# A change to a kernel

A Trainium2 kernel in raw Bass. Each change is traced through the code before it is run; then its result is given, and at the end why.

## The inputs

From the reference program:

~~~python
D_MODEL = 1024
BATCH = 1
SEQ = 512
DEPTH = 2
DEC_BATCH = 8
DEC_SEQ = 8
PAST_LEN = 256
PAGE_SIZE = 128
N_MIXERS = 2
N_A_LAYERS = (DEPTH + 1) // 2
N_B_LAYERS = DEPTH // 2
A_HEADS = 8
A_KDIM = 128
A_VDIM = 256
A_QK_WIDTH = A_HEADS * A_KDIM
A_V_WIDTH = A_HEADS * A_VDIM
A_CHUNK = 32
B_GROUPS = ((128, 1), (512, 4), (2048, 16))
B_HEADS_PER_GROUP = 4
B_HEAD_DIM = 128
B_N_HEADS = len(B_GROUPS) * B_HEADS_PER_GROUP
B_WIDTH = B_N_HEADS * B_HEAD_DIM
B_QBLOCK = 128
ROPE_THETA = 10000.0
EPS = 1e-6
kernel_name = 'hgrn2_dilated_swa_adaln_decode_step'
_drawn_inputs = setup_inputs
def setup_inputs(seed: int = 0) -> dict:
    key = jax.random.key(seed)
    ks = jax.random.split(key, 24)
    nrm = jax.random.normal
    f32 = jnp.float32
    Hg, hd = B_HEADS_PER_GROUP, B_HEAD_DIM
    return {
        'x_prompt': nrm(ks[0], (BATCH, SEQ, D_MODEL), f32),
        'x_sample': nrm(ks[1], (DEC_BATCH, DEC_SEQ, D_MODEL), f32),
        'state_hgrn': 0.5 * nrm(ks[2], (N_A_LAYERS, DEC_BATCH, A_HEADS, A_KDIM, A_VDIM), f32),
        'cache_kv_w128': nrm(ks[3], (N_B_LAYERS, DEC_BATCH, min(128, PAST_LEN), 2, Hg, hd), f32),
        'cache_kv_w512': nrm(ks[4], (N_B_LAYERS, DEC_BATCH, min(512, PAST_LEN), 2, Hg, hd), f32),
        'cache_kv_w2048': nrm(ks[5], (N_B_LAYERS, DEC_BATCH, min(2048, PAST_LEN), 2, Hg, hd), f32),
        'c_prompt': nrm(ks[6], (BATCH, D_MODEL), f32),
        'c_sample': nrm(ks[7], (DEC_BATCH, D_MODEL), f32),
        'norm_w': 1.0 + 0.01 * nrm(ks[8], (DEPTH, D_MODEL), f32),
        'ada_w': 0.5 * D_MODEL ** -0.5 * nrm(ks[9], (DEPTH, D_MODEL, 3 * D_MODEL), f32),
        'ada_b': 0.01 * nrm(ks[10], (DEPTH, 3 * D_MODEL), f32),
        'a_lower_bounds': 0.1 * nrm(ks[11], (DEPTH, A_QK_WIDTH), f32),
        'a_w_in': D_MODEL ** -0.5 * nrm(ks[12], (N_A_LAYERS, D_MODEL, 2 * A_QK_WIDTH + 2 * A_V_WIDTH), f32),
        'a_b_f': 0.1 * nrm(ks[13], (N_A_LAYERS, A_QK_WIDTH), f32),
        'a_g_norm_w': 1.0 + 0.01 * nrm(ks[14], (N_A_LAYERS, A_VDIM), f32),
        'a_w_out': A_V_WIDTH ** -0.5 * nrm(ks[15], (N_A_LAYERS, A_V_WIDTH, D_MODEL), f32),
        'b_w_in': D_MODEL ** -0.5 * nrm(ks[16], (N_B_LAYERS, D_MODEL, 4 * B_WIDTH), f32),
        'b_q_norm_w': 1.0 + 0.01 * nrm(ks[17], (N_B_LAYERS, B_HEAD_DIM), f32),
        'b_k_norm_w': 1.0 + 0.01 * nrm(ks[18], (N_B_LAYERS, B_HEAD_DIM), f32),
        'b_w_out': B_WIDTH ** -0.5 * nrm(ks[19], (N_B_LAYERS, B_WIDTH, D_MODEL), f32),
    }
def setup_inputs(seed=0):
    import zlib
    import numpy as np
    out = dict(_drawn_inputs(seed))
    spreads = {}
    factors = {'cache_kv_w128': 5.913,
     'cache_kv_w512': 8.0,
     'cache_kv_w2048': 8.0,
     'norm_w': 5.781,
     'a_g_norm_w': 8.0,
     'b_q_norm_w': 8.0,
     'b_k_norm_w': 8.0,
     'a_b_f': 3.167}
    for name, (base, spread) in spreads.items():
        noise = np.random.default_rng([zlib.crc32(name.encode()), seed]).standard_normal(out[name].shape)
        drawn = base * np.exp(spread * noise) if base else spread * noise
        out[name] = __import__('jax').numpy.asarray(drawn.astype(out[name].dtype))
    for name, factor in factors.items():
        out[name] = (out[name] * factor).astype(out[name].dtype)
    return out
~~~

## The kernel

This version passes the check below. Parts that the changes do not touch are left out, as marked.

~~~python
from contextlib import ExitStack
import numpy as np
import concourse.bass as bass
from concourse import mybir
F32 = mybir.dt.float32
F32R = mybir.dt.float32r
U8 = mybir.dt.uint8
ALU = mybir.AluOpType
ACT = mybir.ActivationFunctionType
AX_X = mybir.AxisListType.X
P = 128
D = 1024
KD = D // P
TP = 512
DB, DS = 8, 8
TS = DB * DS
T = TP + TS
# ... lines 18 to 20 left out
NC_ = DB + 1
# ... lines 22 to 31 left out
BH, BHD = 12, 128
# ... lines 33 to 38 left out
RAWS = 3
SPLITS = 3
KVS = 5
# ... lines 42 to 94 left out
        self.eng, self.sem, self.n = eng, sem, 0
# ... lines 96 to 99 left out
def program(nc, I, O):
    with ExitStack() as ctx:
        def sb(name, shape, dt=F32, stack=ctx):
            return stack.enter_context(nc.sbuf_tensor(name, shape, dt))
        def sem(name):
            return ctx.enter_context(nc.semaphore(name))
        def in_place(name, shape):
            stack = ExitStack()
            low = sb(name + "_low", shape, F32R, stack=stack)
# ... lines 109 to 111 left out
        raw = sb("raw", [P, RAWS, HALF])
# ... lines 113 to 115 left out
        h_hi = sb("h_hi", [P, KD, T + TS], F32R)
        h_lo = sb("h_lo", [P, KD, T], F32R)
        h_flat = [h[:].rearrange("p k t -> p (k t)") for h in (h_hi, h_lo)]
        oz_low = in_place("oz", [P, 2 * AH, T])
        oz = sb("oz", [P, 2 * AH, T])
# ... lines 121 to 123 left out
        ada = sb("ada", [P, 2, 3 * KD, NC_])
        PARAMS = (("ada_b", 2 * 3 * KD), ("norm_w", 2 * KD), ("a_lower_bounds", 2 * AH), ("a_b_f", AH), ("a_g_norm_w", 2))
        NPAR = sum(n for _, n in PARAMS)
        params = sb("params", [P, NPAR])
        lb = sb("lb", [P, 2, AH])
        at_par = lambda i: params[:, sum(n for _, n in PARAMS[:i]):sum(n for _, n in PARAMS[:i + 1])]
# ... lines 130 to 133 left out
        amp = sb("amp", [P, KD, NC_])
# ... lines 135 to 138 left out
        ada_t0 = X[:, 3, 0:16 * NC_].rearrange("p (m n) -> p m n", n=NC_)
# ... lines 140 to 144 left out
        raw_in = [sem(f"raw_in{i}") for i in range(RAWS)]
        raw_split = sem("raw_split")
        raw_used = sem("raw_used")
        hi_done = sem("hi_done")
# ... lines 149 to 151 left out
        x_t, x_sb = sem("x_t"), sem("x_sb")
        ada_done, amp_done = sem("ada_done"), sem("amp_done")
        adr_done, adt_done = sem("adr_done"), sem("adt_done")
        n_sq, n_ms, n_r, n_xr, n_lo = (sem(f"n_{x}") for x in "sq ms r xr lo".split())
# ... lines 156 to 179 left out
        kv_in = [sem(f"kv_in{i}") for i in range(KVS)]
# ... lines 181 to 183 left out
        cs_in, ws_exp, ps_scaled = sem("cs_in"), sem("ws_exp"), sem("ps_scaled")
        pts_ready, pts_read, v_copied, os1_read, vc_used = (
# ... lines 186 to 196 stand in the diff
        oh_done, ol_done = sem("oh_done"), sem("ol_done")
        stream = []
        def cols(w, k0, nk, c0, width):
            return w[k0 * P:(k0 + nk) * P, c0:c0 + width].rearrange("(k p) c -> p k c", p=P)
        def piece(key, w, k0, nk, c0, width, freed):
            stream.append((key, cols(w, k0, nk, c0, width), nk, width, freed))
        aw, ow, adaw = I["a_w_in"][0], I["a_w_out"][0], I["ada_w"]
        count = {"split": 0, "used": 0}
        def split_piece(key, w, k0, nk, c0, width, ticket):
            count["split"] += 1
            split_no[key] = (count["split"] - 1, ticket)
            piece(key, w, k0, nk, c0, width, (raw_split, count["split"]))
# ... lines 209 to 213 left out
        def ada_piece(n):
            used_piece(("ada", n), adaw[n // 24], 0, KD, n % 24 * P, P)
# ... lines 216 to 237 left out
        def unit_piece(key, k0, pairs):
# ... lines 239 to 242 left out
            stream.append((key, src, 2, 4 * P, (raw_split, count["split"])))
# ... lines 244 to 257 left out
        for m in range(KD):
            for kk in range(2):
# ... lines 260 to 262 left out
                stream.append((key, bo_heads[:, 2 * kk:2 * kk + 2, :, m * P:(m + 1) * P], 6, P,
                               (raw_split, count["split"])))
        index = {x[0]: n for n, x in enumerate(stream)}
        split_keys = [x[0] for x in stream if x[0] in split_no]
        def loads_of(src):
            return len(src) if isinstance(src, list) else 2 if len(src.shape) == 4 else 1
        FIRST = index[("a", 0, 0)]
        FIRST_SPLIT = split_no[("a", 0, 0)][0]
# ... lines 271 to 277 stand in the diff
            return load_in[homes[n - FIRST]] if n >= FIRST else raw_in[n % RAWS]
        def arrived(eng, key):
            n = index[key]
            if later(key):
                x = homes[n - FIRST]
                loads = sum(loads_of(stream[FIRST + i][1]) for i in range(n - FIRST + 1) if homes[i] == x)
                eng.wait_ge(load_in[x], loads_before[x] + 16 * loads)
            else:
                eng.wait_ge(raw_in[n % RAWS], 16 * sum(loads_of(stream[x][1]) for x in range(n % RAWS, n + 1, RAWS)))
        def raw_buffer(key):
            n = index[key]
            if not later(key):
                return raw[:, n % RAWS, :]
            x = homes[n - FIRST]
            if x < RAWS:
                return raw[:, (FIRST + x) % RAWS, :]
            if x < 5:
                return w_raw[:, (FIRST_SPLIT + x - RAWS) % SPLITS, :]
            return (p12[:].rearrange("p g t c -> p (g t c)"), kcT[:].rearrange("p b c -> p (b c)"))[x - 5]
        def lo_buffer(key):
            if not later(key):
                return w_lo[:, split_no[key][0] % SPLITS, :]
            x = homes[index[key] - FIRST]
            if x < RAWS:
                return raw_low[:, (FIRST + x) % RAWS, :]
            return w_lo[:, (FIRST_SPLIT + x - RAWS) % SPLITS, :] if x < 5 else (p12_low, kcT_low)[x - 5][:]
# ... lines 304 to 316 left out
        def room_for(n):
            if n < FIRST + RAWS:
                return stream[n - RAWS][4]
            x = homes[n - FIRST]
            if x >= 5:
                j = stream[n][0][1]
                return ((pt_ready, 2 * j - 1), (st_ready, 4 * j))[x - 5] if j else (pre_used, 5)
            old = [i for i in range(n - FIRST) if homes[i] == x]
            return consumed(stream[FIRST + old[-1]][0] if old else split_keys[FIRST_SPLIT + x - 2 * RAWS])
        def raw_of(key):
            nk, width = stream[index[key]][2:4]
            return raw_buffer(key)[:, 0:nk * width].rearrange("p (k c) -> p k c", k=nk)
        def parts_of(key):
            nk, width = stream[index[key]][2:4]
            return [w[:, 0:nk * width].rearrange("p (k c) -> p k c", k=nk) for w in (hi_buffer(key), lo_buffer(key))]
        def split_hi(key):
# ... lines 333 to 337 left out
            size = stream[index[key]][2] * stream[index[key]][3]
            act.activation(hi_buffer(key)[:, 0:size], raw_buffer(key)[:, 0:size], ACT.Copy).then_inc(hi_done, 1)
        def split_lo(key):
            dve = nc.vector
            dve.wait_ge(hi_done, split_no[key][0] + 1)
            size = stream[index[key]][2] * stream[index[key]][3]
            dve.tensor_tensor(lo_buffer(key)[:, 0:size], raw_buffer(key)[:, 0:size],
                              hi_buffer(key)[:, 0:size].bitcast(F32), ALU.subtract).then_inc(raw_split, 1)
# ... lines 346 to 355 left out
        def project_T(t, key, ks=range(KD), cut=HT):
            nc.tensor.wait_ge(raw_split, split_no[key][0] + 1)
            s = begin(t) if 0 in ks else t % 2
            wh, wl = parts_of(key)
            for k in ks:
                for i, (a, b) in enumerate(((wh, h_hi), (wh, h_lo), (wl, h_hi))):
# ... lines 362 to 367 left out
        def row_passes(tile, k, wh, wl):
            rows = slice(tile * P, tile * P + P)
            if tile == CH:
                return ((h_hi[:, k, rows], wh), (h_hi[:, k, rows], wl))
            return ((h_hi[:, k, rows], wh), (h_lo[:, k, rows], wh), (h_hi[:, k, rows], wl))
        def project_rows(t, keys, tiles, out_of, between=None):
            begin(t)
            for tile in tiles:
                for k in range(KD):
                    if k % 4 == 0:
                        nc.tensor.wait_ge(raw_split, split_no[keys[k // 4]][0] + 1)
                    passes = row_passes(tile, k, *parts_of(keys[k // 4]))
                    for i, (a, b) in enumerate(passes):
# ... lines 381 to 386 left out
        def low_half(n, src, dst):
            nc.scalar.activation(dst, src[TS:P], ACT.Copy).then_inc(low_out, 1)
        def add_halves(n, src, low, out):
            nc.vector.wait_ge(low_out, n + 1)
            parts = [low, src[0:TS]]
# ... lines 392 to 394 left out
        def project_ada(n, bank):
            key = ("ada", n)
# ... lines 397 to 400 left out
                last = nc.tensor.matmul(PJ[q:q + 32, bank, n % 4 * P:n % 4 * P + P], scT[:, k, :], w[:, k, :],
                                        start=(k < 4), stop=(k >= 4))
# ... lines 403 to 410 stand in the diff
            last.then_inc(pre_used, 1)
        def first_ada_rows(eng, i, copy):
            c, src = FIRST_ADA[i]
            eng.wait_ge(pre_used, i + 1)
            copy(adr0[:, c], src).then_inc(adr_done, 1)
        def turn_ada(rows, c, out):
            nc.tensor.wait_ge(adr_done, c + 1)
            for q in range(4):
                last = nc.tensor.matmul(out[:, q, :], rows[:, q * P:(q + 1) * P], fold[:], start=True, stop=True)
            last.then_inc(adt_done, 1)
        def turn_ada_groups(c):
# ... lines 422 to 424 left out
                last = nc.tensor.transpose(ada_banks[c // 11][:, q * P:(q + 1) * P], adr[:, q * P:(q + 1) * P], ident[:])
# ... lines 426 to 432 stand in the diff
                    last = pe.matmul(X[q:q + 32, 3, i * P:(i + 1) * P], late_scT[:, k, :], late_w[i][:, k, :],
# ... lines 434 to 447 left out
        def read_ada(layer, m0, m1, src):
            nc.vector.tensor_tensor(ada[:, layer, m0:m1, :], src,
# ... lines 450 to 456 left out
        def make_amp(layer, k0, k1):
            nc.vector.scalar_tensor_tensor(out=amp[:, k0:k1], in0=ada[:, layer, KD + k0:KD + k1, :], scalar=1.0,
# ... lines 459 to 492 left out
        def second_norm_act(act, chain):
            def inverse_root(e, t0, t1):
                act.wait_ge(n_ms, 5 + 2 + e)
                chain(act.activation(rn1[:, t0:t1], X[:, e, 0:t1 - t0], ACT.Ln, bias=eps[:, 0:1], scale=1.0 / D))
                act.activation(rnp[:, t0:t1], rn1[:, t0:t1], ACT.Exp, scale=-0.5).then_inc(n_r, 1)
            for e, (t0, t1) in enumerate(FIRST_HALVES):
                inverse_root(e, t0, t1)
            for n, (k, t0, t1) in enumerate(NORM_PARTS):
                act.wait_ge(n_xr, KD + n + 1)
                act.activation(h_hi[:, k, t0:t1], xa[:, k, t0:t1], ACT.Identity, bias=ada[:, 1, k, 0:1]).then_inc(n_hx, 1)
# ... lines 503 to 506 left out
                if n == 1:
                    act.wait_ge(pre_used, 5)
                    act.activation(late_adr, X[:, 3, :], ACT.Copy).then_inc(adr_done, 1)
            act.wait_ge(n_hs, 3)
            act.activation(h_hi[:, :, TP:T], xa[:, :, TP:T], ACT.Copy).then_inc(n_hx, 1)
        FIRST_HALVES = ((0, TP // 2), (TP // 2, TP))
        NORM_PARTS = tuple((0, *x) for x in FIRST_HALVES) + tuple((k, 0, TP) for k in range(1, KD))
        def amplify(m):
# ... lines 515 to 517 left out
            dve.tensor_scalar(quarters(xa[:, m, 0:TP]), perm(xT1[:, m, 0:TP]), amp[:, m, 0:1], None, ALU.mult)
            dve.tensor_tensor(seqs(xa[:, m, TP:T]), seqs(xT1[:, m, TP:T]),
                              amp[:, m, 1:].unsqueeze(2).to_broadcast([P, DB, DS]), ALU.mult).then_inc(n_xs, 1)
        def second_norm_dve(dve, chain):
            def scale_x(n):
                k, t0, t1 = NORM_PARTS[n]
# ... lines 524 to 530 stand in the diff
            for n in range(2):
                dve.wait_ge(n_r, 2 + n)
                scale_x(n)
            for n in range(2, KD + 1):
                dve.wait_ge(n_xr, KD + n - 1)
                low(n - 2)
                scale_x(n)
                if n == 6:
                    split_lo(("a", 0, 3))
            dve.wait_ge(n_xr, 2 * KD + 1)
            low(KD - 1)
            dve.wait_ge(n_r, 4)
            chain(dve.tensor_tensor(xa[:, :, TP:T], xa[:, :, TP:T],
                                    rnp[:, TP:T].unsqueeze(1).to_broadcast([P, KD, TS]), ALU.mult))
            xs = xa[:, :, TP:T].rearrange("p k (b t) -> p k b t", b=DB)
# ... lines 546 to 552 stand in the diff
        def x_turned(k):
            return PJ[:, 2 * (k % 2), :], PJ[:, 2 * (k % 2) + 1, 0:TS]
# ... lines 555 to 564 left out
        def first_pe(pe):
            pe.wait_ge(s_x[0], 32)
            for k in range(KD):
                if k == KD // 2:
                    pe.wait_ge(s_x[1], 16)
                if k >= 2:
                    pe.wait_ge(x_sb, k - 1)
# ... lines 572 to 585 left out
            first_ada(0)
            first_norm_pe(2)
# ... lines 588 to 619 stand in the diff
                if k == KD - 1:
                    last.then_inc(pj_ready, 1)
        def first_act(act, chain):
            act.wait_ge(ones_done, 2)
            logs_and_exps()
            for k in range(KD):
                if k == 6:
                    split_hi(("w", 0, 0))
                act.wait_ge(x_sb, k + 1)
# ... lines 629 to 632 left out
            chain(act.activation(halves(rn[:]), X[:, 0:2, 0:HT], ACT.Ln, bias=eps[:, 0:1], scale=1.0 / D))
            act.activation(rn[:], rn[:], ACT.Exp, scale=-0.5).then_inc(n_r, 1)
            act.wait_ge(lb_in, 1)
            act.activation(lb[:], lb[:], ACT.Exp).then_inc(lb_exp, 1)
            split_hi(("w", 0, 1))
            copy = lambda out, src: act.activation(out, src, ACT.Copy)
# ... lines 639 to 648 stand in the diff
                    first_ada_rows(act, 3, copy)
        def first_dve(dve, chain):
# ... lines 651 to 657 stand in the diff
                k0, k1 = 4 * half, 4 * half + 4
                dve.wait_ge(adt_done, 2 * half + 2)
                read_ada(0, k0, k1, ada_t0[:, k0:k1])
                read_ada(0, KD + k0, KD + k1, ada_t0[:, KD + k0:KD + k1])
                dve.wait_ge(ada_done, 2 * half + 2)
                make_amp(0, k0, k1)
                dve.wait_ge(amp_done, half + 1)
                xs = oz[:, k0:k1, TP:T].rearrange("p k (b t) -> p k b t", b=DB)
                by = lambda x: x.unsqueeze(3).to_broadcast([P, 4, DB, DS])
                chain(dve.tensor_tensor(xs, xs, by(amp[:, k0:k1, 1:]), ALU.mult))
                dve.tensor_tensor(xs, xs, by(ada[:, 0, k0:k1, 1:]), ALU.add).then_inc(n_hs, 1)
            for k in range(KD):
# ... lines 670 to 672 left out
                dve.tensor_copy(xT[:, k, TP:T], seqs).then_inc(x_sb, 1)
                if k == 6:
                    split_lo(("w", 0, 0))
                if k == 7:
                    first_ada_rows(dve, 0, dve.tensor_copy)
# ... lines 678 to 683 left out
            dve.tensor_copy(lb[:], lbr).then_inc(lb_in, 1)
            dve.wait_ge(x_sb, KD)
# ... lines 686 to 698 stand in the diff
            scale_x(4)
            scale_x(5)
            low(3)
            dve.wait_ge(lb_exp, 1)
            chain(dve.tensor_tensor(lbr[:, 0], lb[:, 0], lb[:, 1], ALU.add))
# ... lines 704 to 712 stand in the diff
        cond = ExitStack()
        scT = sb("scT", [P, KD, 32], stack=cond)
# ... lines 715 to 720 left out
        oz_flat = oz[:].rearrange("p a b -> p (a b)")
        x_row = oz_flat[:, 0:5 * D].rearrange("p (t f) -> p t f", t=5)
        c_row, c_sg = oz_flat[0:NC_, 5 * D:6 * D], oz_flat[0:NC_, 6 * D:7 * D]
        adr0 = oz_flat[:, 7 * D:9 * D].rearrange("p (c n) -> p c n", c=4)
# ... lines 725 to 769 left out
        def pool_scan(pool, h):
# ... lines 771 to 773 left out
            seqs = lambda ap: ap[:, TP:T].rearrange("p (n t) -> p n t", t=DS)
            nc.gpsimd.tensor_tensor(qz[:, b, :, 0:DS], seqs(qe[:, b]), seqs(q_[:, b]), ALU.mult).then_inc(qe_done, 1)
# ... lines 776 to 792 left out
        def act_step(act, chain, h):
# ... lines 794 to 800 left out
            def z_sigmoid(h, j):
                act.wait_ge(pj_ready, ticket_w(h, 4 + j) + 1)
                act.activation(halves(oz[:, 2 * h + j, :]), pj(j), ACT.Sigmoid).then_inc(z_sig, 1)
# ... lines 804 to 819 left out
            if end:
# ... lines 821 to 824 left out
                act.activation(sq0[:, 0, TP:T], X[:, 1, 0:TS], ACT.Ln, bias=eps[:, 0:1], scale=1.0 / ADV).then_inc(ms_read, 1)
                act.wait_ge(ms_read, f + 1)
                act.activation(sq0[:, 0, :], sq0[:, 0, :], ACT.Exp, scale=-0.5).then_inc(r_done, 1)
# ... lines 828 to 839 left out
            if new:
# ... lines 841 to 843 left out
                act.activation(halves(fg[:]), pj(1), ACT.Sigmoid, bias=bf[:, h:h + 1]).then_inc(pj_read[1], 1)
# ... lines 845 to 852 left out
                act.activation(v_[:, b, 0:CH, :].rearrange("p c v -> p (c v)"),
                               PJ[:, 0:2, :].rearrange("p e n -> p (e n)"), ACT.Copy).then_inc(pj_read[0], 1)
            if scan:
                act.wait_ge(kt_ready, g + 1)
                act.activation(kr[:].rearrange("p c k -> p (c k)"), X[:, 3, :], ACT.Copy).then_inc(kr_done, 1)
                if new:
                    level_exps(4, 5)
                if h == AH:
                    act.wait_ge(up_ready, g + 1)
                    act.wait_ge(sp_out, 16 * g)
                    act.activation(sc[:, 0], X[:, 0, 0:ADV], ACT.Copy).then_inc(at_done, 1)
                act.wait_ge(orow_ready, g + 1)
                act.activation(orow[:], X[:, 2, 0:ADV], ACT.Copy).then_inc(orow_done, 1)
            if new:
                level_exps(5 if scan else 6, XS)
            if new:
# ... lines 869 to 872 left out
                if h < AH - 1:
                    act.wait_ge(raw_used, 4 + 4 * h)
                    act.activation(adr[:], PJ[:, 3, :], ACT.Copy).then_inc(adr_done, 1)
# ... lines 876 to 946 left out
        def dve_step(dve, chain, h):
# ... lines 948 to 969 left out
            if end:
                dve.wait_ge(r_done, f + 1)
                for j in range(2):
# ... lines 973 to 976 left out
                    dve.tensor_tensor(oz[:, 2 * f + j], oz[:, 2 * f + j], sq0[:, 1], ALU.mult).then_inc(fin_done, 1)
# ... lines 978 to 1006 left out
            if new:
# ... lines 1008 to 1010 left out
                for i in range(8):
# ... lines 1012 to 1018 left out
                    if i == 1:
                        dve.wait_ge(eb_done, h + 1)
                        dve.tensor_copy(dl[:, b, 0:CH], qe[:, b, P - 1:TP:P])
                        dve.tensor_copy(dl[:, b, CH:], qe[:, b, TP + DS - 1:T:DS]).then_inc(dl_done, 1)
# ... lines 1023 to 1278 left out
        def pe_out(pe, name, m, blocks):
            layer, nk = (0, 8) if name == "out0" else (1, 6)
            t = (OUT0, OUT1)[layer] + m
            for n in blocks:
                if n % nk == 0:
                    pe.wait_ge(raw_split, split_no[(name, m, n // nk)][0] + 1)
# ... lines 1285 to 1288 left out
                wh, wl = parts_of((name, m, n // nk))
# ... lines 1290 to 1301 left out
        def oz_hi(n0, n1):
            act = nc.scalar
            act.wait_ge(pj_ready, OUT0)
            for n in range(n0, n1):
                act.wait_ge(fin_done, n + 1)
                act.activation(o_hi(n), oz[:, n, :], ACT.Copy).then_inc(oh_done, 1)
# ... lines 1308 to 1346 left out
        kvc = sb("kvc", [P, KVS, DB, BHD], stack=st2)
# ... lines 1348 to 1364 left out
        wx, cx = (in_tail(3, CH) for _ in range(2))
        mn, den = in_tail(CH), in_tail(CH)
        nms, sms, wxs, cxs = (in_tail(3) for _ in range(4))
# ... lines 1368 to 1400 left out
        kv_total, kv_count = [], [0] * KVS
        def kv_tile(j, i):
            return (8 * j + i) % KVS
# ... lines 1404 to 1410 stand in the diff
                sp.wait_ge(*((kc_t, 4 * jj + ii + 1) if ii < 4 else (vc_used, jj + 1)))
            slot = m % KVS
            src = I[CACHES[n]][0, :, :, side, j, :].rearrange("b k c -> k b c")
            if n == 3:
                parts = [(kvc[16 * x:16 * x + 16, slot], src[x:PAST:16]) for x in range(DS)]
            else:
                k0 = P * (n == 2)
                parts = [(kvc[:, slot], src[k0:k0 + P])]
            for dst, ap in parts:
# ... lines 1420 to 1426 stand in the diff
            i0 = 24 if g == 0 else 0
            out = out.rearrange("(i q r) c -> q i r c", q=4, r=4)
# ... lines 1429 to 1444 left out
        after = {}
# ... lines 1446 to 1468 left out
        def rope_act(act, chain, j, u, c):
# ... lines 1470 to 1480 left out
            if u and c < CH:
# ... lines 1482 to 1484 left out
                act.activation(vr[:, 1:3, c, :], unit_tile(j, u, c)[:, 2 * BHD:].rearrange("p (g c) -> p g c", g=2),
                               ACT.Copy).then_inc(v_copied, 1)
            chain(ins)
            chain(act.activation(rr[0:p, n % 2, 0:vectors], ssum[0:p, n % 2, 0:vectors], ACT.Ln, bias=eps[0:p, 0:1],
                                 scale=1.0 / BHD))
            act.activation(rr[0:p, n % 2, 0:vectors], rr[0:p, n % 2, 0:vectors], ACT.Exp, scale=-0.5).then_inc(a_rr, 1)
        def rope_dve(dve, chain, j, u, c):
            n = tile_no(j, u, c)
            src, p, vectors = roped(j, u, c)
            if c == CH:
# ... lines 1495 to 1497 left out
                if u:
                    low, high, out = seq_sum[:, 2 * BHD:], high[:, 2 * BHD:], vr[0:TS, 1:3, CH, :]
                    dve.tensor_tensor(out, *(x.rearrange("p (g c) -> p g c", g=2) for x in (low, high)),
# ... lines 1501 to 1546 left out
        def unit_part(pe, j, u, c, p):
            key = ("a", j, 4 * u + p)
            pe.wait_ge(raw_split, split_no[key][0] + 1)
            for k in range(2):
                passes = row_passes(c, 2 * p + k, *parts_of(key))
                for i, (a, b) in enumerate(passes):
# ... lines 1553 to 1595 left out
        def pe_first_rows(pe):
# ... lines 1597 to 1599 left out
            def product(c, k, those=range(3)):
                passes = row_passes(c, k, *parts[k // 2])
                order = (0, 2, 1)[0:len(passes)] if c < CH else (0, 1)
                for i, x in enumerate(order):
# ... lines 1604 to 1608 left out
            for k in range(BY_BLOCK):
                if k == 3:
                    turn_late_ada(pe)
                if k % 2 == 0:
                    pe.wait_ge(raw_split, split_no[("a", 0, k // 2)][0] + 1)
                for n, part in enumerate(NORM_PARTS):
# ... lines 1615 to 1621 stand in the diff
                    for c in tiles:
                        product(c, k, range(2, 3))
# ... lines 1624 to 1634 stand in the diff
                if k == KD - 1:
                    last.then_inc(tiles_ready, 1)
# ... lines 1637 to 1675 left out
        def pe_kt(pe, j, n):
            pe.wait_ge(kv_in[kv_tile(j, n)], kv_value(j, n))
# ... lines 1678 to 1688 left out
        def own(buf, b):
            c0 = 32 * b - DS * (b % 4)
# ... lines 1691 to 1788 left out
        def pe_ms(pe, a):
            pe.wait_ge(pts_read, a + 1)
            pe.wait_ge(pt_read, 2 * a + 2)
            for i in range(4, 8):
                pe.wait_ge(kv_in[kv_tile(a, i)], kv_value(a, i))
# ... lines 1794 to 1867 left out
        def pe_last(pe):
            j = GH - 1
            tickets = {k: (ticket_a(j, k), ("a", j, k)) for k in range(8, 12)}
# ... lines 1871 to 1901 left out
        def act_attention(act, chain, j):
            a, old = j - 1, j > 0
            def qkt(g):
# ... lines 1905 to 1913 left out
                act.activation(qkT[:, g, :, TP:T], X[:, 2, 0:2 * P].rearrange("p (s t) -> p s t", s=2)[:, :, 0:TS],
                               ACT.Copy).then_inc(qkt_read, 1)
            def rows_out(a):
                act.wait_ge(vc_used, a + 1)
                act.activation(prow.rearrange("p g c -> p (g c)"), X[:, 2, 0:3 * P], ACT.Copy).then_inc(prow_done, 1)
            def pt_bank(a, i):
                return last_or(a, 2 * i, 0)
            def pt_out(a, i):
# ... lines 1922 to 1924 left out
                act.activation(pt_flat[:, x0:x0 + (2 * TP if i else 7 * P)],
                               X[:, pt_bank(a, i):pt_bank(a, i) + 2, :].rearrange("p e n -> p (e n)")[:, 0:(2 * TP if i else 7 * P)],
                               ACT.Copy).then_inc(pt_read, 1)
            def kt(n):
# ... lines 1929 to 1931 left out
                act.activation(kcT[:].rearrange("p (e b) k -> p e (b k)", e=2), X[:, 0:2, :], ACT.Copy).then_inc(kc_read, 1)
            def exps(g):
                act.wait_ge(s_max, 3 * j + g + 1)
                for r in range(CH):
                    if g == 0:
                        x, low, total = p0[:, r, 0 if r else P:], nat[:, 0, r:r + 1], nat[:, 1, r:r + 1]
                    else:
                        x, low, total = p12[:, g - 1, r, :], nm[:, g, r:r + 1], sm[:, g, r:r + 1]
# ... lines 1940 to 1946 left out
            def z_sigmoid(k):
                act.wait_ge(pj_ready, ticket_a(j, k) + 1)
                act.activation(halves(oz[:, (k - 9) * GH + j, :]), pj(ticket_a(j, k)), ACT.Sigmoid).then_inc(za_sig, 1)
            def vt0_out():
# ... lines 1951 to 1957 left out
                act.activation(vt0[:, TP:T], PJ[:, 2 * s + 1, HP:HS], ACT.Copy).then_inc(pj_read[s], 1)
            def v0_out():
                act.wait_ge(v0_t, j + 1)
                act.activation(vr[:, 0, 0:CH, :], X[:, 0, :].rearrange("p (t c) -> p t c", c=P), ACT.Copy)
                act.activation(vr[0:TS, 0, CH, :], X[0:TS, 1, 0:P], ACT.Copy).then_inc(v0_done, 1)
# ... lines 1963 to 1977 left out
            def o1_hi(n0, n1):
                for n in range(n0, n1):
# ... lines 1980 to 1982 left out
                    act.activation(o_hi(n), oz[:, n % 3 * GH + n // 3, :], ACT.Copy).then_inc(oh_done, 1)
# ... lines 1984 to 2072 left out
        def dve_attention(dve, chain, j):
            a, old = j - 1, j > 0
            def mask(g):
# ... lines 2076 to 2096 left out
                low = nm[:, g] if g else nat[:, 0]
                dve.tensor_scalar(low, low, SCALE, None, ALU.mult).then_inc(s_max, 1)
# ... lines 2099 to 2110 left out
            def weigh(n, nmx, w, low, n_max, maxes, done):
# ... lines 2112 to 2114 left out
                dve.tensor_tensor(w, low.unsqueeze(1).to_broadcast([n, 3, low.shape[1]]), nmx, ALU.subtract).then_inc(done, 1)
# ... lines 2116 to 2255 left out
            if j == GH - 1:
# ... lines 2257 to 2261 left out
                split_lo(("out1", 0, 0))
# ... lines 2263 to 2266 left out
                split_lo(("out1", 0, 1))
# ... lines 2268 to 2281 left out
                split_lo(("out1", 1, 0))
# ... lines 2283 to 2296 left out
        def load_attention_constants(sp):
            for dst, src in ((cs_raw[:, 0], I["c_cos"]), (cs_raw[:, 1], I["c_sin"]), (swaps, I["c_swap"]),
                             *((there, src) for _, there, src in masks),
# ... lines 2300 to 2310 left out
        def act_y(act, m):
# ... lines 2312 to 2315 left out
            act.activation(yr[:, m % 2, 0:CH, :], X[:, bank, :].rearrange("p (t f) -> p t f", t=CH), ACT.Copy)
            act.activation(yr[TS:P, m % 2, CH, :], X[TS:P, bank + 1, 0:P], ACT.Copy).then_inc(y_read, 1)
# ... lines 2318 to 2326 left out
        def _(sp):
# ... lines 2328 to 2330 left out
            sp.dma_start(x_row[0:TS, CH, :], I["x_sample"].rearrange("b t f -> (b t) f")).then_inc(s_x[0], 16)
            sp.dma_start(x_row[:, 0:CH, D // 2:D], x_tiles[:, :, D // 2:D]).then_inc(s_x[1], 16)
# ... lines 2333 to 2339 stand in the diff
                    first_ada_in(2)
                if n == 2:
                    first_ada_in(1)
                    first_ada_in(3)
                if n >= RAWS:
                    sp.wait_ge(*room_for(n))
                dst = raw_of(key)
                if isinstance(src, list):
                    for x, columns in enumerate(src):
                        sp.dma_start(dst[:, :, x * P:(x + 1) * P], columns).then_inc(landing(n), 16)
                elif loads_of(src) == 2:
# ... lines 2351 to 2354 left out
                if key == ("w", 0, 2):
                    sp.wait_ge(x_sb, KD)
# ... lines 2357 to 2371 left out
                if key[0] == "out0" and key[1] in (3, 4):
                    i = 2 * (key[1] - 3) + key[2]
                    sp.dma_start(late_w[i], cols(adaw[1], 0, KD, (20 + i) * P, P)).then_inc(pre_in[0], 16)
# ... lines 2375 to 2394 left out
        def _(pool):
# ... lines 2396 to 2406 left out
            for h in range(AH + 1):
                if h < AH:
                    pool_scan(pool, h)
                if 1 <= h <= AH - 2:
# ... lines 2411 to 2417 stand in the diff
            nc.gpsimd.memset(pz[:], 0.0).then_inc(zeros_done, 1)
            pool.wait_ge(zeros_done, 1)
            pool.wait_ge(tab_done, 1)
            for j in range(GH):
# ... lines 2422 to 2425 left out
                for g in range(3):
# ... lines 2427 to 2432 left out
                    nc.gpsimd.tensor_copy(qs[:, :, 0:DS], qkT[:, g, 0, TP:T].rearrange("p (b t) -> p b t", b=DB)).then_inc(qs_done, 1)
        @block.scalar
        def _(act):
# ... lines 2436 to 2469 left out
        def _(dve):
# ... lines 2471 to 2477 left out
            split_lo(("w", 0, 2))
# ... lines 2479 to 2488 left out
            for m in range(KD):
                split_out(split_lo, "out0", m)
# ... lines 2491 to 2519 left out
        def _(pe):
# ... lines 2521 to 2556 left out
def kernel(**inputs):
# ... lines 2558 to 2560 left out
    arrays, I, O = {}, {}, {}
    given = {name: np.ascontiguousarray(inputs[name]) for name in INPUTS}
    given.update(constants())
    for name, a in given.items():
        arrays[f"in_{name}_dram"] = a
        I[name] = nc.dram_tensor(f"in_{name}_dram", a.shape, mybir.dt.from_np(a.dtype), kind="ExternalInput").ap()
# ... lines 2567 to 2571 left out
~~~

## The check

Each version is built for the chip and then run in the instruction-level simulator with its race detector on. The run must end, and the outputs must be finite and agree with the reference within bounds. A version can fail by a data race, a semaphore race, a deadlock, NaN or inf, wrong values, a read of memory that it has not written, or a refusal by the build. The simulator fills memory that was never written with NaN and refuses most reads of bytes that still belong to an earlier tile.

## Change 1, to the kernel above

~~~diff
--- before.py
+++ after.py
@@ -186,11 +186,12 @@
             sem(x) for x in "pts_ready pts_read v_copied os1_read vc_used".split())
         parked1, unparked1, y_t, y_read = (sem(x) for x in "parked1 unparked1 y_t y_read".split())
         y_out = [sem("y_out0"), sem("y_out1")]
-        n_hx = sem("n_hx")
+        n_hx, HX0 = sem("n_hx"), KD + 2
         par_in, par_t, par_done = sem("par_in"), sem("par_t"), sem("par_done")
         swap_in, swap_out, swap_read = sem("swap_in"), sem("swap_out"), sem("swap_read")
         low_out, seq_added = sem("low_out"), sem("seq_added")
         pre_in, pre_used = [sem(f"pre_in{i}") for i in range(4)], sem("pre_used")
+        pre_half = kv_in[0:4]
         sq_sum, n_xs, n_hs = sem("sq_sum"), sem("n_xs"), sem("n_hs")
         zeros_done = sem("zeros_done")
         tiles_ready, half_used = sem("tiles_ready"), sem("half_used")
@@ -271,7 +272,7 @@
         UNIT_HOME = (0, 1, 2, 3, 4, 5, 6, 0, 1, 2, 3, 4)
         homes = [UNIT_HOME[n % 12] if n < 12 * GH else (n - 12 * GH) % 5 for n in range(len(stream) - FIRST)]
         load_in = [raw_in[(FIRST + x) % RAWS] for x in range(RAWS)] + [pre_in[1], pre_in[2], pre_in[3], s_x[1]]
-        loads_before = [16 * sum(loads_of(x[1]) for x in stream[(FIRST + r) % RAWS:FIRST:RAWS]) for r in range(RAWS)] + [64, 64, 64, 16]
+        loads_before = [16 * sum(loads_of(x[1]) for x in stream[(FIRST + r) % RAWS:FIRST:RAWS]) for r in range(RAWS)] + [32, 32, 32, 16]
         def later(key):
             return index[key] >= FIRST
         def landing(n):
@@ -403,8 +404,11 @@
             last.then_inc(raw_used, 1)
         def first_ada(i):
             c, out = FIRST_ADA[i]
-            nc.tensor.wait_ge(pre_in[c], 64)
             for k in range(KD):
+                if k == 0:
+                    nc.tensor.wait_ge(pre_half[c], 32)
+                if k == KD // 2:
+                    nc.tensor.wait_ge(pre_in[c], 32)
                 q = k % 4 * 32
                 last = nc.tensor.matmul(out[q:q + 32, :], scT[:, k, :], pre[:, 4 * c + k // 2, k % 2 * 512:k % 2 * 512 + 512],
                                         start=(k < 4), stop=(k >= 4))
@@ -426,7 +430,7 @@
             last.then_inc(adt_done, 1)
         def late_ada(pieces):
             pe = nc.tensor
-            pe.wait_ge(pre_in[0], 64 + 64)
+            pe.wait_ge(pre_in[0], 32 + 64)
             for i in pieces:
                 for k in range(KD):
                     q = k % 4 * 32
@@ -524,7 +528,7 @@
                 dve.tensor_tensor(xa[:, k, t0:t1], xa[:, k, t0:t1], rnp[:, t0:t1], ALU.mult).then_inc(n_xr, 1)
             def low(n):
                 k, t0, t1 = NORM_PARTS[n]
-                dve.wait_ge(n_hx, KD + n + 1)
+                dve.wait_ge(n_hx, HX0 + n + 1)
                 dve.scalar_tensor_tensor(out=h_lo[:, k, t0:t1], in0=xa[:, k, t0:t1], scalar=ada[:, 1, k, 0:1],
                                          in1=h_hi[:, k, t0:t1].bitcast(F32), op0=ALU.add, op1=ALU.subtract).then_inc(n_lo, 1)
             dve.wait_ge(n_xs, KD)
@@ -546,7 +550,7 @@
             dve.tensor_tensor(xs, xs, ada[:, 1, 0:KD, 1:].unsqueeze(3).to_broadcast([P, KD, DB, DS]),
                               ALU.add).then_inc(n_hs, 1)
             low(KD)
-            dve.wait_ge(n_hx, 2 * KD + 2)
+            dve.wait_ge(n_hx, HX0 + KD + 2)
             for low_seqs in (h_lo[:, :, TP:T], h_hi[:, :, T:T + TS]):
                 ins = dve.tensor_tensor(low_seqs, xa[:, :, TP:T], h_hi[:, :, TP:T].bitcast(F32), ALU.subtract)
             ins.then_inc(n_lo, 1)
@@ -588,32 +592,40 @@
             first_norm_pe(3)
             first_norm_pe(4)
             pe.wait_ge(s_fold, 16)
+            pe.wait_ge(x_sb, KD)
             turn_ada(adr0[:, 0], 0, ada_t0[:, 0:4])
-            pe.wait_ge(x_sb, KD)
             first_ada(1)
             turn_ada(adr0[:, 2], 1, ada_t0[:, 8:12])
-            for _ in range(10):
+            for _ in range(6):
                 pe.matmul(X[:, 2, 0:P], ones[:], ones[:], start=True, stop=True)
+            first_tickets(pe, 0, (0, 1), (0, 2))
+            first_tickets(pe, 0, (0, 1), (1,))
             first_ada(2)
-            for k in range(KD - 2):
-                first_tickets(pe, k, range(2))
-                if k == 1:
-                    turn_ada(adr0[:, 1], 2, ada_t0[:, 4:8])
-                if k == 2:
-                    pe.wait_ge(n_r, 1)
-                    first_ada(3)
-                if k == 3:
-                    turn_ada(adr0[:, 3], 3, ada_t0[:, 12:16])
+            first_tickets(pe, 1, (0, 1), (0, 1, 2))
+            turn_ada(adr0[:, 1], 2, ada_t0[:, 4:8])
+            pe.wait_ge(n_r, 1)
+            first_ada(3)
+            first_tickets(pe, 2, (0, 1), (0, 1, 2))
+            turn_ada(adr0[:, 3], 3, ada_t0[:, 12:16])
+            first_tickets(pe, 3, (0, 1), (0, 1, 2))
+            first_tickets(pe, 4, (0, 1), (0, 2))
+            first_tickets(pe, 4, (0, 1), (1,))
+            first_tickets(pe, 5, (0, 1), (0, 1, 2))
             for t in range(2):
-                for k in range(KD - 2, KD):
-                    first_tickets(pe, k, (t,))
-        def first_tickets(pe, k, tickets):
-            pe.wait_ge(n_hx, k + 1)
-            pe.wait_ge(n_lo, k + 1)
+                for k in (6, 7):
+                    first_tickets(pe, k, (t,), (0, 1, 2))
+        def first_tickets(pe, k, tickets, products):
+            pe.wait_ge(n_hx, k + 1 + (k + 3) // 4)
+            if 1 in products:
+                pe.wait_ge(n_lo, k + 1)
             for t in tickets:
-                pe.wait_ge(raw_split, t + 1)
                 wh, wl = parts_of(("w", 0, t))
-                for i, (a, b) in enumerate(((wh, h_hi), (wh, h_lo), (wl, h_hi))):
+                for i in products:
+                    if i == 2:
+                        pe.wait_ge(raw_split, t + 1)
+                    else:
+                        pe.wait_ge(hi_done, t + 1)
+                    a, b = ((wh, h_hi), (wh, h_lo), (wl, h_hi))[i]
                     for e in range(2):
                         last = pe.matmul(PJ[:, 2 * t + e, 0:HT], a[:, k, :], b[:, k, e * HT:(e + 1) * HT],
                                          start=(k == 0 and i == 0), stop=(k == KD - 1 and i == 2))
@@ -639,10 +651,15 @@
             for k in range(KD):
                 act.wait_ge(n_xr, k + 1)
                 act.wait_ge(amp_done, k // 4 + 1)
-                chain(act.activation(oz[:, k, 0:TP], oz[:, k, 0:TP], ACT.Identity, scale=amp[:, k, 0:1],
-                                     bias=ada[:, 0, k, 0:1]))
-                act.wait_ge(n_hs, k // 4 + 1)
-                act.activation(h_hi[:, k, 0:T], oz[:, k, :], ACT.Copy).then_inc(n_hx, 1)
+                x, scale, bias = oz[:, k, 0:TP], amp[:, k, 0:1], ada[:, 0, k, 0:1]
+                if k % 4 == 0:
+                    act.activation(h_hi[:, k, 0:TP], x, ACT.Identity, scale=scale, bias=bias)
+                    act.wait_ge(n_hs, k // 4 + 1)
+                    act.activation(h_hi[:, k:k + 4, TP:T], oz[:, k:k + 4, TP:T], ACT.Copy).then_inc(n_hx, 1)
+                    act.activation(x, x, ACT.Identity, scale=scale, bias=bias).then_inc(n_hx, 1)
+                else:
+                    chain(act.activation(x, x, ACT.Identity, scale=scale, bias=bias))
+                    act.activation(h_hi[:, k, 0:TP], x, ACT.Copy).then_inc(n_hx, 1)
                 if k == 1:
                     first_ada_rows(act, 2, copy)
                 if k == 3:
@@ -651,7 +668,7 @@
             def scale_x(k):
                 dve.tensor_tensor(oz[:, k, 0:TP], xT[:, k, 0:TP], rn[:, 0:TP], ALU.mult).then_inc(n_xr, 1)
             def low(k):
-                dve.wait_ge(n_hx, k + 1)
+                dve.wait_ge(n_hx, k + 2 + k // 4)
                 dve.tensor_tensor(h_hi[:, k, T:T + TS], oz[:, k, TP:T], h_hi[:, k, TP:T].bitcast(F32), ALU.subtract)
                 dve.tensor_tensor(h_lo[:, k, :], oz[:, k, :], h_hi[:, k, 0:T].bitcast(F32), ALU.subtract).then_inc(n_lo, 1)
             def amplitudes(half):
@@ -686,13 +703,13 @@
             dve.wait_ge(n_r, 1)
             chain(dve.tensor_tensor(oz[:, 0:KD, TP:T], xT[:, :, TP:T],
                                     rn[:, TP:T].unsqueeze(1).to_broadcast([P, KD, TS]), ALU.mult))
+            first_ada_rows(dve, 1, dve.tensor_copy)
             scale_x(0)
+            amplitudes(0)
+            split_lo(("w", 0, 1))
+            low(0)
             scale_x(1)
-            first_ada_rows(dve, 1, dve.tensor_copy)
-            amplitudes(0)
             scale_x(2)
-            low(0)
-            split_lo(("w", 0, 1))
             low(1)
             scale_x(3)
             low(2)
@@ -704,9 +721,9 @@
             chain(dve.reciprocal(lbr[:, 1], lbr[:, 0]))
             chain(dve.tensor_tensor(lb[:, 0], lb[:, 0], lbr[:, 1], ALU.mult))
             chain(dve.tensor_scalar(lb[:, 1], lb[:, 0], -1.0, 1.0, ALU.mult, ALU.add))
-            amplitudes(1)
             scale_x(6)
             scale_x(7)
+            amplitudes(1)
             for k in range(4, KD):
                 low(k)
         ctx.enter_context(nc.allow_non_contiguous_dma("weights by feature block"))
@@ -1404,7 +1421,7 @@
         def kv_load(sp, j, i):
             m, n, side = 8 * j + i, i % 4, i // 4
             if m == 0:
-                sp.wait_ge(n_hx, 2 * KD + 2)
+                sp.wait_ge(n_hx, HX0 + KD + 2)
                 sp.wait_ge(n_lo, 2 * KD + 2)
             if m >= KVS:
                 jj, ii = divmod(m - KVS, 8)
@@ -1420,7 +1437,8 @@
                 sp.dma_start(dst, ap).then_inc(kv_in[slot], 16)
         def kv_value(j, i):
             m = 8 * j + i
-            return 16 * sum(DS if x % 4 == 3 else 1 for x in range(m % KVS, m + 1, KVS))
+            before = 32 if m % KVS < len(pre_half) else 0
+            return before + 16 * sum(DS if x % 4 == 3 else 1 for x in range(m % KVS, m + 1, KVS))
         def store_rows(sp, side, g, j, tiles, done):
             name = ("kv128", "kv512", "kv2048")[g]
             out = O[name + "_prompt"][0, 0, :, side, j, :]
@@ -1615,7 +1633,7 @@
                     if part[0] != k:
                         continue
                     tiles = range(CH) if k else range(2 * n, 2 * n + 2)
-                    pe.wait_ge(n_hx, KD + n + 1)
+                    pe.wait_ge(n_hx, HX0 + n + 1)
                     for c in tiles:
                         product(c, k, range(0, 2))
                     pe.wait_ge(n_lo, KD + n + 1)
@@ -1624,11 +1642,11 @@
             pe.wait_ge(raw_split, split_no[("a", 0, 3)][0] + 1)
             for c in range(CH):
                 for k in range(BY_BLOCK, KD):
-                    pe.wait_ge(n_hx, KD + k + 2)
+                    pe.wait_ge(n_hx, HX0 + k + 2)
                     pe.wait_ge(n_lo, KD + k + 2)
                     last = product(c, k)
                 last.then_inc(tiles_ready, 1)
-            pe.wait_ge(n_hx, 2 * KD + 2)
+            pe.wait_ge(n_hx, HX0 + KD + 2)
             pe.wait_ge(n_lo, 2 * KD + 2)
             for k in range(KD):
                 last = product(CH, k)
@@ -2333,7 +2351,7 @@
             def first_ada_in(c):
                 for q in range(4):
                     sp.dma_start(pre[:, 4 * c + q, :].rearrange("p (k c) -> p k c", k=2),
-                                 cols(adaw[0], 2 * q, 2, c * 512, 512)).then_inc(pre_in[c], 16)
+                                 cols(adaw[0], 2 * q, 2, c * 512, 512)).then_inc((pre_half, pre_in)[q // 2][c], 16)
             first_ada_in(0)
             for n, (key, src, nk, width, freed) in enumerate(stream):
                 if n == 1:
@@ -2411,7 +2429,7 @@
                     pool.wait_ge(sq_done, h)
                     nc.gpsimd.tensor_tensor(sq0[:, 0], sq0[:, 0], sq0[:, 1], ALU.add).then_inc(sum_done, 1)
             pool.wait_ge(n_lo, 2 * KD + 2)
-            pool.wait_ge(n_hx, 2 * KD + 2)
+            pool.wait_ge(n_hx, HX0 + KD + 2)
             pool.wait_ge(parked1, 16)
             nc.gpsimd.memset(qs, 0.0).then_inc(zeros_done, 1)
             pool.wait_ge(pre_used, 5)
~~~

### Trace

1. The hunks in order.
 - Semaphore block: `HX0 = KD + 2` = 10; `pre_half = kv_in[0:4]`.
 - `loads_before`: pre_in[1..3] offsets go from 64 to 32.
 - `first_ada`: one wait of 64 becomes `pre_half[c]` 32 at k=0 and `pre_in[c]` 32 at k=4.
 - `late_ada`: 64+64 becomes 32+64.
 - Second norm, kv_load, `pe_first_rows`, pool: the n_hx base moves from KD to HX0.
 - `first_pe`: x_sb wait moved up, 6 warm-up matmuls for 10, products reordered, PJ banks 0-3.
 - `first_tickets`: takes a product list; waits on n_hx, n_lo, hi_done, raw_split.
 - `first_act`: k=0 and k=4 write h_hi directly, and TP:T is copied for four k at once.
 - `first_dve`: `low` wait, order of scale_x, amplitudes, split_lo and first_ada_rows.
 - `kv_value` adds 32 on slots 0-3; `first_ada_in` signals `(pre_half, pre_in)[q // 2][c]`.

2. Names. `kv_in` is created well above `pre_half` and has KVS=5 members, so the slice gives four. KD is global. Nothing is used before it exists.

3. Input halves. q=0,1 signal pre_half[c], q=2,3 signal pre_in[c], 2 x 16 = 32 each. `first_ada` reads `pre[:, 4 * c + k // 2]`: k=0..3 reads q=0,1 and k=4..7 reads q=2,3. Two DMAs share each semaphore, but the wait is for their full total, so the DMA page's warning about partial counts does not bite.

4. Can another increment meet these waits? kv loads on kv_in[0..3] start only after SP waits `n_hx, HX0 + KD + 2` = 20. ACT reaches that count after `first_ada_rows(act, 3, copy)`, which waits pre_used 4, i.e. after all four first_ada calls on PE. The reuse is ordered. `kv_value` for m=0 gives 32+16 = 48; m=3 (n=3, eight loads) gives 32+128 = 160; m=4 uses kv_in[4], where `before` is 0; m=5 returns to slot 0 with 32+16+16 = 64. Correct. pre_in[1..3] now hold 32, matching [32, 32, 32, 16]; pre_in[0] gets four late_w loads, 32+64 = 96. Correct.

5. n_hx in the first norm. ACT emits: k=0 sequences 1, x 2; k=1..3 give 3, 4, 5; k=4 sequences 6, x 7; k=5..7 give 8, 9, 10. The total is HX0. PE waits k+1+(k+3)//4: k=0:1, k=1:3, k=2:4, k=3:5, k=4:6, k=5:8, k=6:9, k=7:10. Each covers the h_hi it reads. DVE `low` waits k+2+k//4: 2, 3, 4, 5, 7, 8, 9, 10. Each covers the finished oz row too, since for k=0 and 4 the in-place write is the second increment.

6. Is h_hi[:, 0, 0:TP] complete at n_hx 1? Its activation has no increment; the following copy has it. ScalarE is strict FIFO by the skill's TensorE page, and the passing code signals pairs this way (`yr[:, m % 2, 0:CH, :]`, then the incremented copy). The copy's increment completes after the earlier activation.

7. ACT hazards. The first activation reads x and the third overwrites x, unchained. This is a write after a read on one engine, with another activation between them. No ACT instruction reads the in-place result. `h_hi[:, k:k + 4, TP:T]` reads oz TP:T, supplied by n_hs 1 or 2 for exactly four k. Numerically h_hi is the same function rounded to F32R, and low subtracts it from fp32 oz. Does the F32R write differ from the copied fp32 value? Even if it did, h_lo takes the difference.

8. Does the ACT in-place write race another engine? scale_x(0) precedes through n_xr 1; low(0) waits for 2; PE does not read oz rows. PE reads h_hi[:, 0, 0:T] while DVE writes T:T+TS, disjoint columns. The batched sequence copy writes rows 1-3 before PE is released for them at 3, 4, 5.

9. Deadlock walk. DVE's first_ada_rows 1 waits pre_used 2. PE gets there after the norm sums, x_sb 8, adr_done 1 (DVE at k=7) and first_ada(1), none needing scale_x. Then adr_done 2, turn 1, adt_done 2, amplitudes(0), n_hs 1, amp_done 1. ACT k=0 gives n_hx 2; DVE split_lo(("w",0,1)) needs hi_done 2, issued by ACT before its loop. low(0) gives n_lo 1. PE's (0,2) for tickets 0 and 1 needs raw_split 2, supplied. Then (1,) needs n_lo 1, then first_ada(2).
 ACT k=1 needs n_xr 2 from scale_x(1), then pre_used 3: supplied. PE k=1 needs n_hx 3 and n_lo 2; low(1) needs 3. Turn 2 needs adr_done 3. first_ada(3), then k=2 with n_hx 4 and n_lo 3. ACT k=3 then copies row 3 at pre_used 4; turn 3 needs adr_done 4. DVE low(3) needs 5, reached before ACT's row copy. lb_exp is issued by ACT before its loop. amplitudes(1) needs adt_done 4, supplied after PE k=2. ACT k=4 then gets amp_done 2 and n_hs 2; PE k=3 needs n_lo 4, already given. The last trips need 10 and 8. No cycle.

10. PSUM banks. Turns write X bank 3. Turn 2 comes after PE's n_hx 3, which follows amplitudes(0)'s reads of bank 3 through amp_done and n_hs; amplitudes(1) reads after turn 3. FIRST_ADA's outputs are left out. In the former order ACT's copy of row 2 was unordered with tickets writing PJ 0-3, so output 2 cannot lie there in a version that passes; the later first_ada(2) adds no new neighbour. first_ada(3) keeps its n_r wait. The warm-up writes X bank 2 at the same place, after adr_done 2.

11. Accumulation. For each t and e, k=0, i=0 issues first with start; i=2 and i=1 accumulate; k=7 ends at i=2 with stop. Each PJ bank holds one group. All 24 products occur: k=0 and k=4 are split as (0,2)+(1), the others are whole. `last.then_inc(pj_ready, 1)` at k=7 fires once per ticket. Product 0 and product 1 use wh with hi_done t+1; product 2 uses wl with raw_split t+1. For ticket 1 product 1, wl is not read.

12. DVE order. scale_x(6), scale_x(7) move ahead of amplitudes(1): these write columns 0:TP while amplitudes writes TP:T. oz rows 0-7 span 8 x 576 = 4608 floats, inside x_row (5120), whose readers ended by x_sb 8; adr0 starts at 7168. No overlap. The chained TP:T product is still followed by a chain before amplitudes.

13. Second norm. NORM_PARTS has 9 entries plus the final copy, so n_hx goes 11..20. low(n) waits 10+n+1, low(8) 19, the end 20; PE block k waits 10+k+2, the index of part k+1. Correct. Other n_hx or kv_in waits in omitted lines, if any, cannot be checked.

14. Weighing. Every count traced agrees. The riskiest new access is PE's read of h_hi[:, 0, 0:TP] at n_hx 1, closed by the FIFO copy `h_hi[:, k:k + 4, TP:T]` carrying the increment; next is the unchained in-place overwrite of x. The forecast is a pass.

Verdict before the run: it passes the check (chance of passing: 85 in 100).

### Result

The version passed the check. It also gave the right result on a Trainium2 chip.

## Why change 1 passed

A near version failed with a data race:

~~~text
RaceCondition: Single-core race (core 0)
WRITE(h_hi) without proper synchronization with prior op READ(h_hi) which is PE instruction #5011, but this WRITE is only synchronized with PE instructions through #4992.
Prior Instruction I-11168 :  PE Matmult out=[dt.float32@PJ_set:[[2048, 128], [1, 512]]] in=[dt.float32r@raw_low_set+2048:[[3072, 128], [1, 512]], dt.float32r@h_hi_set:[[5120, 128], [1, 128]]] start_tensor_calc=False stop_tensor_calc=False tile_size=(128, 128) tile_position=(0, 0) 
[cut]
~~~

From that version to this one:

~~~diff
--- before.py
+++ after.py
@@ -187,5 +187,5 @@
         parked1, unparked1, y_t, y_read = (sem(x) for x in "parked1 unparked1 y_t y_read".split())
         y_out = [sem("y_out0"), sem("y_out1")]
-        n_hx = sem("n_hx")
+        n_hx, HX0 = sem("n_hx"), KD + 2
         par_in, par_t, par_done = sem("par_in"), sem("par_t"), sem("par_done")
         swap_in, swap_out, swap_read = sem("swap_in"), sem("swap_out"), sem("swap_read")
@@ -529,5 +529,5 @@
             def low(n):
                 k, t0, t1 = NORM_PARTS[n]
-                dve.wait_ge(n_hx, KD + n + 1)
+                dve.wait_ge(n_hx, HX0 + n + 1)
                 dve.scalar_tensor_tensor(out=h_lo[:, k, t0:t1], in0=xa[:, k, t0:t1], scalar=ada[:, 1, k, 0:1],
                                          in1=h_hi[:, k, t0:t1].bitcast(F32), op0=ALU.add, op1=ALU.subtract).then_inc(n_lo, 1)
@@ -551,5 +551,5 @@
                               ALU.add).then_inc(n_hs, 1)
             low(KD)
-            dve.wait_ge(n_hx, 2 * KD + 2)
+            dve.wait_ge(n_hx, HX0 + KD + 2)
             for low_seqs in (h_lo[:, :, TP:T], h_hi[:, :, T:T + TS]):
                 ins = dve.tensor_tensor(low_seqs, xa[:, :, TP:T], h_hi[:, :, TP:T].bitcast(F32), ALU.subtract)
@@ -1422,5 +1422,5 @@
             m, n, side = 8 * j + i, i % 4, i // 4
             if m == 0:
-                sp.wait_ge(n_hx, 2 * KD + 2)
+                sp.wait_ge(n_hx, HX0 + KD + 2)
                 sp.wait_ge(n_lo, 2 * KD + 2)
             if m >= KVS:
@@ -1634,5 +1634,5 @@
                         continue
                     tiles = range(CH) if k else range(2 * n, 2 * n + 2)
-                    pe.wait_ge(n_hx, KD + n + 1)
+                    pe.wait_ge(n_hx, HX0 + n + 1)
                     for c in tiles:
                         product(c, k, range(0, 2))
@@ -1643,9 +1643,9 @@
             for c in range(CH):
                 for k in range(BY_BLOCK, KD):
-                    pe.wait_ge(n_hx, KD + k + 2)
+                    pe.wait_ge(n_hx, HX0 + k + 2)
                     pe.wait_ge(n_lo, KD + k + 2)
                     last = product(c, k)
                 last.then_inc(tiles_ready, 1)
-            pe.wait_ge(n_hx, 2 * KD + 2)
+            pe.wait_ge(n_hx, HX0 + KD + 2)
             pe.wait_ge(n_lo, 2 * KD + 2)
             for k in range(KD):
@@ -2430,5 +2430,5 @@
                     nc.gpsimd.tensor_tensor(sq0[:, 0], sq0[:, 0], sq0[:, 1], ALU.add).then_inc(sum_done, 1)
             pool.wait_ge(n_lo, 2 * KD + 2)
-            pool.wait_ge(n_hx, 2 * KD + 2)
+            pool.wait_ge(n_hx, HX0 + KD + 2)
             pool.wait_ge(parked1, 16)
             nc.gpsimd.memset(qs, 0.0).then_inc(zeros_done, 1)
~~~

The easiest place to break was the running count of `n_hx`. The first norm used to raise it KD = 8 times. Now k=0 and k=4 each raise it twice, giving 10. Every second-norm wait counts on from that total, and `n_hx, HX0 = sem("n_hx"), KD + 2` moves them all. `pe.wait_ge(n_hx, HX0 + n + 1)` asks 11 for part 0, ACT's first second-norm increment.

The near version kept `KD + n + 1`, which is 9 for part 0. The first norm alone meets that, and each later wait passes two increments early. PE could then read `h_hi` before ACT's `act.activation(h_hi[:, k, t0:t1], ...)` wrote it. The message shows this: a WRITE(h_hi) synchronized with PE only through #4992, while the read is #5011, a matmul with a 128-column `h_hi` operand and a 512-column `raw_low` operand into PJ. Those shapes fit the row products of `pe_first_rows`. The writer is not named, but the read starts at offset 0 of `h_hi` and spans 128 columns, so it is `h_hi[:, 0, 0:128]`. Of the second-norm writes printed, only ACT's for part 0 overlaps it; DVE's write to columns T:T+TS does not.

The deciding rule comes from code and message: a wait on a cumulative semaphore must count every earlier increment. Before the change, 8 increments and base KD agreed.

The trace in hindsight. Step 13 decided it, on the count of 10 from step 5: it recounted 11..20 for the second norm and matched the HX0 waits, the very lines the near version lacked. Step 10 inferred where the left-out FIRST_ADA output 2 cannot lie from the earlier version passing. Step 6 rested partly on that code's habit of signalling pairs; the pass settles that for the simulator, and the chip gave the right result. Step 13's doubt about unseen n_hx or kv_in waits is settled by the pass as far as the check sees.

To carry over. When a change adds increments to a semaphore that later phases count on from, recount the total and move the base of every later wait on it, on every engine and queue.
